# A change to a kernel

A Trainium2 kernel in raw Bass for eight cores. Each change is traced through the code before it is run; then its result is given, and at the end why.

## The inputs

From the reference program:

~~~python
D_MODEL = 1024
BATCH = 8
SEQ = 2048
DEPTH = 2
DEC_BATCH = 128
DEC_SEQ = 8
PAST_LEN = 16384
PAGE_SIZE = 128
LRU_WIDTH = 3 * D_MODEL // 2
LRU_BLOCKS = 8
LRU_BLOCK = LRU_WIDTH // LRU_BLOCKS
LRU_CONV = 4
LRU_C = 8.0
GLA_HEADS = 4
GLA_DK = D_MODEL // (2 * GLA_HEADS)
GLA_DV = D_MODEL // GLA_HEADS
GLA_RANK = 16
GLA_TAU = 16.0
GLA_CHUNK = 64
D_FF = ((8 * D_MODEL // 3 + 127) // 128) * 128
FFN_CONV = 3
NORM_EPS = 1e-6
IN_SIZES = (LRU_WIDTH, LRU_WIDTH, GLA_HEADS * GLA_DK, GLA_HEADS * GLA_DK, GLA_HEADS * GLA_DV,
            GLA_HEADS * GLA_DV, GLA_RANK, D_MODEL, D_MODEL)
N_IN = sum(IN_SIZES)
kernel_name = "hybrid_rglru_gla_convffn_adaln_step"
def setup_inputs(seed: int = 0) -> dict:
    key = jax.random.key(seed)
    ks = iter(jax.random.split(key, 40))
    f32 = jnp.float32
    def nrm(shape, scale=1.0):
        return jax.random.normal(next(ks), shape, f32) * scale
    D = D_MODEL
    a0 = jax.random.uniform(next(ks), (DEPTH, LRU_WIDTH), f32, 0.9, 0.999)
    s = a0 ** (1.0 / LRU_C)
    lam = jnp.log(s) - jnp.log1p(-s)
    return {
        'x_prompt': nrm((BATCH, SEQ, D)),
        'x_sample': nrm((DEC_BATCH, DEC_SEQ, D)),
        'c_prompt': nrm((BATCH, D)),
        'c_sample': nrm((DEC_BATCH, D)),
        'state_lru_h': nrm((DEPTH, DEC_BATCH, LRU_WIDTH)),
        'state_lru_conv': nrm((DEPTH, DEC_BATCH, LRU_CONV - 1, LRU_WIDTH)),
        'state_gla': nrm((DEPTH, DEC_BATCH, GLA_HEADS, GLA_DK, GLA_DV)),
        'state_ffn_conv': nrm((DEPTH, DEC_BATCH, FFN_CONV - 1, D_FF)),
        'ada_w': nrm((DEPTH, D, 6 * D), 0.3 * D ** -0.5),
        'ada_b': nrm((DEPTH, 6 * D), 0.01),
        'norm_mix_g': 1.0 + nrm((DEPTH, D), 0.02),
        'norm_ffn_g': 1.0 + nrm((DEPTH, D), 0.02),
        'w_in': nrm((DEPTH, D, N_IN), D ** -0.5),
        'lru_conv_w': nrm((DEPTH, LRU_CONV, LRU_WIDTH), LRU_CONV ** -0.5),
        'lru_conv_b': nrm((DEPTH, LRU_WIDTH), 0.01),
        'lru_wa': nrm((DEPTH, LRU_BLOCKS, LRU_BLOCK, LRU_BLOCK), LRU_BLOCK ** -0.5),
        'lru_ba': nrm((DEPTH, LRU_WIDTH), 0.01),
        'lru_wx': nrm((DEPTH, LRU_BLOCKS, LRU_BLOCK, LRU_BLOCK), LRU_BLOCK ** -0.5),
        'lru_bx': nrm((DEPTH, LRU_WIDTH), 0.01),
        'lru_lambda': lam,
        'gla_w_lr': nrm((DEPTH, GLA_RANK, GLA_HEADS * GLA_DK), GLA_RANK ** -0.5),
        'gla_b_lr': nrm((DEPTH, GLA_HEADS * GLA_DK), 0.01),
        'gla_norm_g': 1.0 + nrm((DEPTH, GLA_DV), 0.02),
        'w_branch_a': nrm((DEPTH, LRU_WIDTH, D), LRU_WIDTH ** -0.5),
        'w_branch_b': nrm((DEPTH, GLA_HEADS * GLA_DV, D), (GLA_HEADS * GLA_DV) ** -0.5),
        'w_out': nrm((DEPTH, D, D), D ** -0.5),
        'ffn_w_up': nrm((DEPTH, D, 2 * D_FF), D ** -0.5),
        'ffn_conv_w': nrm((DEPTH, FFN_CONV, D_FF), FFN_CONV ** -0.5),
        'ffn_conv_b': nrm((DEPTH, D_FF), 0.01),
        'ffn_w_down': nrm((DEPTH, D_FF, D), D_FF ** -0.5),
        'final_norm_g': 1.0 + nrm((D,), 0.02),
    }
~~~

## The kernel

This version passes the check below. Parts that the changes do not touch are left out, as marked.

~~~python
import numpy as np
from contextlib import ExitStack
import concourse.bass as bass
import concourse.mybir as mybir
from concourse.bass_utils import run_bass_kernel_spmd
F32 = mybir.dt.float32
BF16 = mybir.dt.bfloat16
AF = mybir.ActivationFunctionType
ALU = mybir.AluOpType
MUL, ADD = ALU.mult, ALU.add
NCORES = 8
D = 1024
# ... lines 13 to 18 left out
V_ADAB, V_GMIX, V_GFFN, V_LCW, V_LCB, V_LBA, V_LBX, V_LLAM, V_BLR, V_FCW, V_FCB, V_GFIN, NV = \
    0, 48, 56, 64, 112, 124, 136, 148, 160, 164, 230, 252, 260
GROUPS = [(0, 6, False), (6, 6, False), (12, 4, True)]
NG = len(GROUPS)
NMAX = 768
# ... lines 24 to 27 left out
GN = [768, 768, 640]
# ... lines 29 to 47 left out
    def up(self, *key):
        assert key not in self.now, key
        self.n += self.step
        self.now[key] = self.n
        return self.sem, self.step
    def mark(self, *key):
        self.now[key] = self.n
    def at(self, *key):
        if self.book.final:
            return self.sem, self.known[key]
        return self.sem, self.step
class Ring:
    def __init__(self, tiles):
        self.tiles, self.i, self.free, self.place, self.was = tiles, 0, [None] * len(tiles), {}, {}
    def give(self, key, sig, *done):
        self.give_at(self.i % len(self.tiles), key, sig, *done)
        self.i += 1
    def give_at(self, i, key, sig, *done):
# ... lines 66 to 68 left out
        self.free[i] = (sig, done)
# ... lines 70 to 74 left out
class Banks:
    RANGES = {"X": (0, 1, 2), "L": (3, 4), "G": (5, 6, 7), "H": (3, 5, 6, 7), "all": range(8), "out": range(6), "dn": range(4)}
    def __init__(self, tiles):
        self.tiles, self.free, self.place, self.i = tiles, [None] * len(tiles), {}, {}
    def take(self, name, key, sig, *done):
# ... lines 80 to 82 left out
        return self.take_bank(nums[i % len(nums)], key, sig, *done)
    def take_bank(self, i, key, sig, *done):
        was, self.free[i] = self.free[i], (sig, done)
# ... lines 86 to 106 left out
def program(book):
# ... lines 108 to 112 left out
    dx = [din("x%d" % g, (128, 8, GN[g])) for g in range(NG)]
    dcT = din("cT", (128, 8, 17))
    dvec = din("vec", (2, 128, NV))
# ... lines 116 to 140 left out
    with ExitStack() as ctx:
        def sb(name, shape, dt=F32):
            return ctx.enter_context(nc.sbuf_tensor(name, list(shape), dt))
        def sig(name, step=1):
            return Sig(book, ctx, nc, name, step)
        xTf = sb("xT", (128, 8 * NMAX))
        xT = xTf[:, :].rearrange("p (k n) -> p k n", n=NMAX)
# ... lines 148 to 155 left out
        actT = [U[:, 0:22 * n].rearrange("p (c n) -> p c n", n=n) for n in GN]
        smpT = U[:, 17920:17920 + 1536].bitcast(F32)
        slab_t = [sb("slab%d" % i, (128, 4096), BF16)[:, :] for i in range(5)]
        GF = sb("GF", (128, 16 * WMAX), BF16)
        gf_t = [GF[:, i * 2 * WMAX:(i + 1) * 2 * WMAX].bitcast(F32) for i in range(8)]
        xb_t = [sb("xb%d" % i, (128, WMAX), BF16)[:, :] for i in range(6)]
        kes_t = [sb("kes%d" % i, (128, 512), BF16)[:, :] for i in range(2)]
        atm_t = [sb("atm%d" % i, (128, 512), BF16)[:, :] for i in range(2)]
        ONB = sb("ONB", (128, 3 * 1024), BF16)
        on_t = [ONB[:, i * 1024:(i + 1) * 1024] for i in range(3)]
        QD = [[R2[:, h * n:(h + 1) * n] for h in range(4)] for n in GN]
        KD = [[R2[:, (4 + h) * n:(5 + h) * n] for h in range(4)] for n in GN]
        og1_t, modg_t = GF[:, 0:4096], GF[:, 4096:6144]
        scg_t = [R2[:, i * 2048:(i + 1) * 2048] for i in range(3)]
        l_t = [xTf[:, i * WMAX:(i + 1) * WMAX] for i in range(16)] + \
              [R2[:, 6144 + i * 2 * WMAX:6144 + (i + 1) * 2 * WMAX].bitcast(F32) for i in range(8)]
        kee = sb("kee", (128, 512), BF16)
        km_t = [sb("km%d" % i, (128, 512), BF16)[:, :] for i in range(2)]
        s0f_t = [GF[:, i * 1024:(i + 1) * 1024].bitcast(F32).rearrange("p (s v) -> p s v", v=256) for i in range(4)]
        qdm_t = [GF[:, 4096 + i * 512:4608 + i * 512].rearrange("p (s t) -> p s t", t=32) for i in range(2)]
        os_t = [GF[:, 5120 + i * 512:5632 + i * 512].bitcast(F32) for i in range(2)] + \
               [U[:, 19456 + i * 512:19968 + i * 512].bitcast(F32) for i in range(2)]
        s0b_t = [R2[:, 5120 + i * 512:5120 + (i + 1) * 512].rearrange("p (s v) -> p s v", v=256) for i in range(2)] + \
                [U[:, 20992:21504].rearrange("p (s v) -> p s v", v=256)]
        vec = [sb("vecs%d" % l, (128, NV)) for l in range(2)]
        gn = [sb("gns%d" % l, (128, 256)) for l in range(2)]
        der = [sb("der%d" % l, (128, 52)) for l in range(2)]
        cT = gf_t[1][:, 0:136].rearrange("p (k s) -> p k s", s=17)
        scT = sb("scT", (128, 8, 17), BF16)
        modT = [sb("modT%d" % l, (128, 48, 17)) for l in range(2)]
        A1 = [sb("A1_%d" % l, (128, 8, 17)) for l in range(2)]
        A2 = [sb("A2_%d" % l, (128, 8, 17)) for l in range(2)]
        S32 = [sb("S32_%d" % l, (128, 4, 256)) for l in range(2)]
        Sbf = [sb("Sbf%d" % l, (128, 4, 256), BF16) for l in range(2)]
        HS = [sb("HS%d" % l, (128, 12)) for l in range(2)]
        HH = [[sb("HH%d_%d" % (l, i), (128, 8, 3), BF16) for i in range(2)] for l in range(2)]
        LHo = sb("LHo", (128, 12, 3))
        FHo = sb("FHo", (128, 22, 2))
        identf = gf_t[0][:, 0:128]
        identb = sb("identb", (128, 128), BF16)
        onesb = sb("onesb", (128, 128), BF16)
        maskP = sb("maskP", (128, 128))
        maskS = sb("maskS", (128, 128))
        M16 = sb("M16", (128, 16))
        M4 = sb("M4", (128, 4))
        Rp = sb("Rp", (128, WMAX))
        lrT = sb("lrT", (16, NMAX), BF16)
        wlri = [sb("wlri%d" % l, (128, 8, 16), BF16) for l in range(2)]
        wlr = sb("wlr", (16, 512), BF16)
        lhs_t = smpT[:, 0:192].rearrange("p (c s) -> p c s", s=16)
        lcs_t = smpT[:, 192:768].rearrange("p (c s j) -> p c s j", s=16, j=3)
        ONF = ONB[:, :].bitcast(F32)
        fcs_t = ONF[:, 0:704].rearrange("p (c s j) -> p c s j", s=16, j=2)
        fco_t = ONF[:, 704:1408].rearrange("p (c s j) -> p c s j", s=16, j=2)
        Dt = sb("Dt", (128, 4, 6))
        Ds = sb("Ds", (128, 4, 16))
        hz = sb("hz", (128, 16))
        ssq = sb("ssq", (128, 24))
        junk = sb("junk", (128, 256), BF16)
        warm = sb("warm", (128, 64))
        epsc = sb("epsc", (128, 1))
        banks = Banks([ctx.enter_context(nc.psum_tensor("ps%d" % i, [128, 512], F32))[:, :] for i in range(8)])
        konst = sig("konst")
        in_vec, in_c, in_lri, in_wlr = sig("in_vec", 16), sig("in_c", 16), sig("in_lri", 16), sig("in_wlr", 16)
        in_x = [sig("in_x%d" % k, 16) for k in range(8)]
        re_x = [sig("re_x%d" % k, 16) for k in range(8)]
        st_x, st_y = sig("st_x", 16), sig("st_y", 16)
        in_lc, in_fc = sig("in_lc", 16), sig("in_fc", 16)
        out_lc, out_fc, out_S, out_p = sig("out_lc", 16), sig("out_fc", 16), sig("out_S", 16), sig("out_p", 16)
        landed = [sig("landed%d" % i, 16) for i in range(5)]
        landed_og, landed_mod = sig("landed_og", 16), sig("landed_mod", 16)
        landed_mg = [sig("landed_mg%d" % i, 16) for i in range(3)]
        s0_in = [sig("s0_in%d" % i, 16) for i in range(4)]
        s0_out = [sig("s0_out%d" % i, 16) for i in range(4)]
        set_act, set_dve = sig("set_act"), sig("set_dve")
        mod_pe, mod_dve = sig("mod_pe"), sig("mod_dve")
        nrm_pe, nrm_act, nrm_dve, halo = sig("nrm_pe"), sig("nrm_act"), sig("nrm_dve"), sig("halo")
        gla_pe, gla_act, gla_dve, gla_pool = sig("gla_pe"), sig("gla_act"), sig("gla_dve"), sig("gla_pool")
        lru_pe, lru_act, lru_dve, lru_pool = sig("lru_pe"), sig("lru_act"), sig("lru_dve"), sig("lru_pool")
        mrg_pe, mrg_act, mrg_dve = sig("mrg_pe"), sig("mrg_act"), sig("mrg_dve")
        prj_pe, prj_dve = sig("prj_pe"), sig("prj_dve")
        ffn_pe, ffn_act, ffn_dve = sig("ffn_pe"), sig("ffn_act"), sig("ffn_dve")
        def smp(g):
            return GROUPS[g][2]
        def ntile(g):
            return GROUPS[g][1] + (1 if smp(g) else 0)
        def unit(u):
            return u // 2, u % 2
        TA = [{2: [0], 3: [1], 4: [2], 5: [3], 6: [4], 7: [5]}] * 2 + [{2: [0], 3: [1], 4: [2], 5: [3]}]
        TN = [{4: [0], 5: [1], 6: [2], 7: [3], 8: [4, 5]}] * 2 + [{4: [0], 5: [1], 6: [2], 7: [3], 8: [4]}]
        GATES = [{6: [0], 7: [1]}] * 2 + [{8: [0, 1]}]
        SH = {3: [0], 4: [1], 5: [2], 6: [3]}
        def og_items(g, u):
            if smp(g):
                return [(4 * (u - 2) + cc, b) for cc in range(4) for b in range(2)] if u in (2, 3) else []
            return [(4 * (u % 2) + cc, u // 2 - 1) for cc in range(4)] if 1 < u < 6 else []
        def mods_br(l, g, u):
            if g or u > 5:
                return []
            places = ["", "g", "gDDBB", "g", "gCCEE", "g"]
            h = (8, 10)[l] + sum(len(s) for s in places[:u])
            return [(h + i, x) for i, x in enumerate(places[u])]
        def tiles_at(g, u):
            return TA[g].get(u, [])
        def next_tile(g, u):
            return TA[g].get(u + 1, [])
        def merge_order():
            return [(0, 0), (1, 0), (0, 1), (1, 1)] + [(m, b) for m in range(2, 8) for b in range(2)]
        def heads_s(g, u):
            return SH.get(u, []) if smp(g) else []
        def up_items():
            first = [(f, b) for b in range(2) for f in range(4)]
            return first + [(f, b) for f in range(4, 22) for b in range(2)]
        def dn_order():
            return [(mo, b) for mo in range(5) for b in range(2)] + [(mo, b) for b in range(2) for mo in range(5, 8)]
        def next_norm(l, g):
            return (1, g, 0) if l == 0 else (1, g, 2)
        slabs = Ring([(slab_t[i], landed[i]) for i in range(5)])
        scgs = Ring([(scg_t[i], landed_mg[i]) for i in range(3)])
        modgs = Ring([(modg_t, landed_mod)])
        mod_at = {}
        gfs = Ring(gf_t)
        xbs = Ring(xb_t)
        kess, atms, ons, kms, qdms = Ring(kes_t), Ring(atm_t), Ring(on_t), Ring(km_t), Ring(qdm_t)
        s0fs = Ring([(s0f_t[i], s0_in[i], s0_out[i]) for i in range(4)])
        s0bs = Ring(s0b_t)
        Ts, Ms, Is, Gs, XCs = Ring(l_t[0:4]), Ring(l_t[4:8]), Ring(l_t[8:12]), Ring(l_t[12:16] + l_t[22:23]), Ring(l_t[16:22])
        xps = Ring([l_t[23][:, 0:192], l_t[23][:, 192:384]])
        def place_norm(l, g, which, order=None, blocks=range(2)):
# ... lines 285 to 398 left out
            for j in range(12):
                for (lm, h) in mods_at("ffn", l, g, j, 12):
                    scgs.give(("mod", lm, h), mod_pe, lm, h)
                    mod_at[(lm, h)] = (scgs, ("mod", lm, h), 0)
            if l == 0:
                place_norm(1, g, 0, dn_order())
            else:
                if g + 1 < NG:
                    place_norm(0, g + 1, 0)
                place_norm(1, g, 2, dn_order())
        for g in range(NG):
            for l in range(2):
                place(l, g)
        def proj(e, out, wv, col0, src, c0, w, kc=8):
            for k in range(kc):
                mm = e.matmul(out[:, :w], lhsT=wv[:, k, col0:col0 + 128], rhs=src[:, k, c0:c0 + w], start=k == 0, stop=k == kc - 1)
            return mm
        def slab(name, l, g):
            if name == "og1" and not smp(g):
                return og1_t, landed_og.at(l, g)
            t, land = slabs.of(name, l, g)
            return t, land.at(name, l, g)
        def pool_setup(e):
            e.memset(identf, 1.0).then_inc(*konst.up("i0"))
            e.wait_ge(*konst.at("i0"))
            e.affine_select(out=identf, in_=identf, pattern=[[1, 128]], compare_op=ALU.is_equal,
                            fill=0.0, base=0, channel_multiplier=-1).then_inc(*konst.up("i1"))
            e.memset(onesb[:], 1.0).then_inc(*konst.up("ones"))
            e.memset(maskP[:], 1.0).then_inc(*konst.up("p0"))
            e.memset(maskS[:], 1.0).then_inc(*konst.up("s0"))
            e.memset(M16[:], 1.0).then_inc(*konst.up("m0"))
            e.memset(Rp[:], 1.0).then_inc(*konst.up("rp0"))
            e.memset(epsc[:], EPS).then_inc(*konst.up("eps"))
            e.wait_ge(*konst.at("eps"))
            e.tensor_copy(out=identb[:], in_=identf).then_inc(*konst.up("ib"))
            e.affine_select(out=maskP[:], in_=maskP[:], pattern=[[1, 128]], compare_op=ALU.is_ge,
                            fill=0.0, base=0, channel_multiplier=-1).then_inc(*konst.up("p1"))
            mS3 = v3(maskS[:], 8)
            e.affine_select(out=mS3, in_=mS3, pattern=[[-8, 16], [0, 8]], compare_op=ALU.is_ge,
                            fill=0.0, base=0, channel_multiplier=1).then_inc(*konst.up("s1"))
            e.affine_select(out=M16[:], in_=M16[:], pattern=[[-8, 16]], compare_op=ALU.is_ge,
                            fill=0.0, base=0, channel_multiplier=1).then_inc(*konst.up("m1"))
            e.memset(v3(Rp[:], 128)[:, :, 0:1], 0.0).then_inc(*konst.up("rp1"))
            e.wait_ge(*konst.at("m1"))
            e.affine_select(out=mS3, in_=mS3, pattern=[[8, 16], [0, 8]], compare_op=ALU.is_ge,
                            fill=0.0, base=7, channel_multiplier=-1).then_inc(*konst.up("s2"))
            e.affine_select(out=M16[:], in_=M16[:], pattern=[[8, 16]], compare_op=ALU.is_ge,
                            fill=0.0, base=7, channel_multiplier=-1).then_inc(*konst.up("m2"))
            e.wait_ge(*konst.at("m2"))
            e.tensor_tensor(out=M4[:], in0=M16[:, 0:4], in1=M16[:, 4:8], op=ADD).then_inc(*konst.up("q1"))
            e.wait_ge(*konst.at("q1"))
            e.tensor_tensor(out=M4[:], in0=M4[:], in1=M16[:, 8:12], op=ADD).then_inc(*konst.up("q2"))
            e.wait_ge(*konst.at("q2"))
            e.tensor_tensor(out=M4[:], in0=M4[:], in1=M16[:, 12:16], op=ADD).then_inc(*konst.up("q3"))
            e.affine_select(out=mS3, in_=mS3, pattern=[[8, 16], [1, 8]], compare_op=ALU.is_ge,
                            fill=0.0, base=0, channel_multiplier=-1).then_inc(*konst.up("s3"))
            for l in range(2):
                e.memset(S32[l][:], 0.0).then_inc(*konst.up("S", l))
                e.memset(Sbf[l][:], 0.0).then_inc(*konst.up("Sb", l))
                e.memset(HS[l][:], 0.0).then_inc(*konst.up("HS", l))
                for i in range(2):
                    e.memset(HH[l][i][:], 0.0).then_inc(*konst.up("HH", l, i))
# ... lines 461 to 483 stand in the diff
                e.tensor_scalar(out=der[l][:, 12:24], in0=der[l][:, 0:12], scalar1=-8.0, scalar2=None, op0=MUL).then_inc(*set_dve.up("m8", l))
                e.tensor_scalar(out=der[l][:, 24:28], in0=vec[l][:, V_BLR:V_BLR + 4], scalar1=-1.0, scalar2=None, op0=MUL)
                e.tensor_scalar(out=der[l][:, 28:40], in0=vec[l][:, V_LBA:V_LBA + 12], scalar1=0.5, scalar2=None, op0=MUL)
                e.tensor_scalar(out=der[l][:, 40:52], in0=vec[l][:, V_LBX:V_LBX + 12], scalar1=0.5, scalar2=None, op0=MUL)
                e.wait_ge(*set_dve.at("m8", l))
                e.tensor_scalar(out=der[l][:, 0:12], in0=der[l][:, 0:12], scalar1=-4.0, scalar2=None, op0=MUL).then_inc(*set_dve.up("der", l))
        def pool_slab(e, name, l, g, src, n):
            t, land = slabs.of(name, l, g)
            wait_if(e, slabs.before(name, l, g))
            e.dma_start(out=t[:, 0:n], in_=src).then_inc(*land.up(name, l, g))
        def pool_mod_first(e):
            for h in (4, 5, 6, 7, 0, 1, 2, 3):
                pool_mod(e, 0, h)
        def pool_mod(e, l, h):
            ring, key, half = mod_at[(l, h)]
            t, land = ring.of(*key)
            if half == 0:
                wait_if(e, ring.before(*key))
            e.dma_start(out=t[:, 2048 * half:2048 * half + 2048], in_=dada[l, h]).then_inc(*land.up("mod", l, h))
        def pe_mod(e, l, h, name="all"):
            pe_mods(e, l, [h], name)
        def pe_mods(e, l, hs, name):
            if hs[0] == 4 and l == 0:
                e.wait_ge(*set_act.at("sc"))
            ps, was = banks.take(name, ("mods", l, hs[0]), mod_dve, l, hs[-1])
            wait_if(e, was)
            for i, h in enumerate(hs):
                ring, key, half = mod_at[(l, h)]
                t, land = ring.of(*key)
                e.wait_ge(*land.at("mod", l, key[2] if ring is not slabs else key[2] + 1))
                wv = slab_k(t[:, 2048 * half:2048 * half + 2048], 8, 256)
                pv = ps[:, 34 * i:34 * i + 34].rearrange("p (m s) -> p m s", s=17)
                mod_in[(l, h)] = pv, hs[-1]
                for mi in range(2):
                    for k in range(8):
                        mm = e.matmul(pv[:, mi, :], lhsT=wv[:, k, mi * 128:(mi + 1) * 128], rhs=scT[:, k, :], start=k == 0, stop=k == 7)
                mm.then_inc(*mod_pe.up(l, h))
        mod_in = {}
        def dve_mod(e, l, h):
            pv, last = mod_in[(l, h)]
            e.wait_ge(*mod_pe.at(l, last))
            e.tensor_tensor(out=modT[l][:, 2 * h:2 * h + 2, :], in0=pv, in1=bc3(vec[l][:, V_ADAB + 2 * h:V_ADAB + 2 * h + 2], 17),
                            op=ADD).then_inc(*mod_dve.up(l, h, "whole"))
            if 8 <= h < 12:
                e.wait_ge(*mod_dve.at(l, h, "whole"))
                e.tensor_scalar(out=modT[l][:, 2 * h:2 * h + 2, :], in0=modT[l][:, 2 * h:2 * h + 2, :], scalar1=0.5, scalar2=None,
                                op0=MUL).then_inc(*mod_dve.up(l, h))
            else:
                mod_dve.mark(l, h)
            if h in (7, 19):
                i = 0 if h == 7 else 1
                At, sc_off, gcol = ((A1[l], 8, V_GMIX), (A2[l], 32, V_GFFN))[i]
                e.wait_ge(*mod_dve.at(l, h))
                e.tensor_scalar(out=At[:], in0=modT[l][:, sc_off:sc_off + 8, :], scalar1=1.0, scalar2=None, op0=ADD).then_inc(*mod_dve.up(l, "one", i))
                e.wait_ge(*mod_dve.at(l, "one", i))
                e.tensor_tensor(out=At[:], in0=At[:], in1=bc3(vec[l][:, gcol:gcol + 8], 17), op=MUL).then_inc(*mod_dve.up(l, "fin", i))
        def sp_x(e, g):
            for k in range(8):
                if k == 0:
# ... lines 543 to 548 stand in the diff
                t, land = slabs.of("mod", 0, 2)
                e.wait_ge(*land.at("mod", 0, 3))
            for k in range(8):
                e.dma_start(out=xT[:, k, c0:c0 + w], in_=dx[0][:, k, c0:c0 + w]).then_inc(*in_x[k].up(0, b))
        def sp_store_x(e, g):
            for (mo, b) in dn_order():
                c0, w = BLOCKS[g][b][0:2]
                e.wait_ge(*prj_dve.at(0, g, "dn", mo, b))
                e.dma_start(out=xsc[g][:, mo, c0:c0 + w], in_=xT[:, mo, c0:c0 + w]).then_inc(*st_x.up(g, mo, b))
        def sp_reload_x(e, l, g):
            e.wait_ge(*lru_dve.at(l, g, "yA", 7, 2))
            if l == 1:
                e.wait_ge(*st_x.at(g, 7, 1))
            for k in range(8):
                e.wait_ge(*mrg_dve.at(l, g, "add", max(k - 1, 0), 1))
                e.dma_start(out=xT[:, k, 0:GN[g]], in_=(dx if l == 0 else xsc)[g][:, k, :]).then_inc(*re_x[k].up(l, g))
        def sp_store_y(e, g):
            for b in range(2):
                c0, w = BLOCKS[g][b][0:2]
                for k in range(8):
                    e.wait_ge(*nrm_dve.at(1, g, 2, "y", b, k))
                    e.dma_start(out=oy[g][:, k, c0:c0 + w], in_=xT[:, k, c0:c0 + w]).then_inc(*st_y.up(g, b, k))
        def x_of(l, which, g):
            return x2T if (l, which) == (0, 0) and g > 0 else xT
        def x_ready(l, g, which, k, b):
            if which == 1:
                return prj_dve.at(l, g, "out", k, b)
            if which == 0 and l == 0:
                return in_x[k].at(g, b)
            return prj_dve.at(0 if which == 0 else 1, g, "dn", k, b)
        def pe_ss(e, l, g, which, b, k, bank):
            w = BLOCKS[g][b][1]
            if k == 0:
                done = (nrm_dve, l, g, 2, "y", b, 7) if which == 2 else (nrm_dve, l, g, which, "free", b)
                ss, was = banks.take_bank(bank, ("ss", l, g, which, b), *done)
                wait_if(e, was)
            ss = banks.of("ss", l, g, which, b)
            e.wait_ge(*nrm_act.at(l, g, which, "sq", b, k))
            e.matmul(ss[:, :w], lhsT=onesb[:], rhs=xbs.of("sq", l, g, which, b, k)[:, :w], start=k == 0, stop=k == 7).then_inc(*nrm_pe.up(l, g, which, b, k))
        def act_sq(e, l, g, which, b, k):
            c0, w = BLOCKS[g][b][0:2]
            wait_if(e, xbs.before("sq", l, g, which, b, k))
            e.wait_ge(*x_ready(l, g, which, k, b))
            e.activation(out=xbs.of("sq", l, g, which, b, k)[:, :w], in_=x_of(l, which, g)[:, k, c0:c0 + w],
                         func=AF.Square).then_inc(*nrm_act.up(l, g, which, "sq", b, k))
        def act_rs(e, l, g, which, b):
            w = BLOCKS[g][b][1]
            ss = banks.of("ss", l, g, which, b)
            e.wait_ge(*nrm_pe.at(l, g, which, b, 7))
            e.activation(out=ss[:, :w], in_=ss[:, :w], func=AF.Ln, scale=1.0 / D, bias=epsc[:, 0:1]).then_inc(*nrm_act.up(l, g, which, "ln", b))
            e.wait_ge(*nrm_act.at(l, g, which, "ln", b))
            e.activation(out=ss[:, :w], in_=ss[:, :w], func=AF.Exp, scale=-0.5).then_inc(*nrm_act.up(l, g, which, "rs", b))
        def dve_t(e, l, g, which, b, k):
            At = (A1, A2)[which][l]
            c0, w, pw, sw = BLOCKS[g][b]
            rs = banks.of("ss", l, g, which, b)
            if k == 0:
                if g == 0:
                    e.wait_ge(*mod_dve.at(l, "fin", which))
                e.wait_ge(*nrm_act.at(l, g, which, "rs", b))
            wait_if(e, gfs.before("t", l, g, which, b, k))
            t = e.scalar_tensor_tensor(out=gfs.of("t", l, g, which, b, k)[:, :pw], in0=x_of(l, which, g)[:, k, c0:c0 + pw], scalar=At[:, k, 0:1],
                                       in1=rs[:, :pw], op0=MUL, op1=MUL)
            t.then_inc(*nrm_dve.up(l, g, which, "t", b, k))
            if k == 7:
                if not sw:
                    nrm_dve.mark(l, g, which, "free", b)
                    return
                for k2 in range(8):
                    tmp = gfs.of("ts", l, g, which, k2)
                    t3 = v3(tmp[:, :sw], 8)
                    wait_if(e, gfs.before("ts", l, g, which, k2))
                    op = e.tensor_tensor(out=tmp[:, :sw], in0=x_of(l, which, g)[:, k2, c0 + pw:c0 + w], in1=rs[:, pw:w], op=MUL)
                    op.then_inc(*nrm_dve.up(l, g, which, "ts", k2))
                    if k2 == 7:
                        nrm_dve.mark(l, g, which, "free", b)
                    e.wait_ge(*nrm_dve.at(l, g, which, "ts", k2))
                    e.tensor_tensor(out=t3, in0=t3, in1=bc3(At[:, k2, 1:17], 8), op=MUL).then_inc(*nrm_dve.up(l, g, which, "ta", k2))
                    e.wait_ge(*nrm_dve.at(l, g, which, "ta", k2))
                    e.tensor_tensor(out=v3(hT[:, k2, 3 + c0 + pw:3 + c0 + w], 8), in0=t3, in1=bc3(modT[l][:, 24 * which + k2, 1:17], 8),
                                    op=ADD).then_inc(*nrm_dve.up(l, g, which, "hs", k2))
        def act_h(e, l, g, which, b, k):
            c0, w, pw, sw = BLOCKS[g][b]
            pl, pg, pw_ = (l, g, 0) if which == 1 else (0, g, 1) if l == 1 else (1, g - 1, 1)
            if (b, k) == (1, 0) and 0 <= pg < NG - 1:
                e.wait_ge(*halo.at(pl, pg, pw_, "out"))
            e.wait_ge(*nrm_dve.at(l, g, which, "t", b, k))
            if (l, g, which) == (0, 0, 0):
                e.wait_ge(*mod_dve.at(0, k // 2))
            e.activation(out=hT[:, k, 3 + c0:3 + c0 + pw], in_=gfs.of("t", l, g, which, b, k)[:, :pw], func=AF.Identity,
                         bias=modT[l][:, 24 * which + k, 0:1]).then_inc(*nrm_act.up(l, g, which, "h", b, k))
        def h_ready(e, l, g, which, b):
            e.wait_ge(*nrm_act.at(l, g, which, "h", b, 7))
            if BLOCKS[g][b][3]:
# ... lines 643 to 645 left out
        def dve_y(e, g, b, k):
# ... lines 647 to 650 left out
            xs = xT[:, k, c0:c0 + w]
            e.scalar_tensor_tensor(out=xs, in0=xs, scalar=vec[1][:, V_GFIN + k:V_GFIN + k + 1], in1=rs[:, :w],
                                   op0=MUL, op1=MUL).then_inc(*nrm_dve.up(1, g, 2, "y", b, k))
        def pool_halo(e, l, g, which, *old_done):
# ... lines 655 to 659 left out
            else:
                e.wait_ge(*konst.at("HH", l, which))
# ... lines 662 to 708 left out
        def act_lg(e, l, g, b, h):
# ... lines 710 to 713 left out
            e.activation(out=e1[:, :w], in_=banks.of("lg", l, g, b, h)[:, :w], func=AF.Exp, scale=-1.0, bias=der[l][:, 24 + h:25 + h]).then_inc(*gla_act.up(l, g, "e1", b, h))
# ... lines 715 to 794 left out
        def act_og(e, l, g, items):
            for (c, b) in items:
                c0, w = BLOCKS[g][b][0:2]
                e.wait_ge(*gla_pe.at(l, g, "og", c, b))
                e.activation(out=yBT[g][:, c, c0:c0 + w], in_=banks.of("og", l, g, c, b)[:, :w],
                             func=AF.Silu).then_inc(*gla_act.up(l, g, "og", c, b))
# ... lines 801 to 823 left out
            e.tensor_tensor(out=v3(atms.of(l, g, t)[:, :], 128), in0=v3(banks.of("at", l, g, t), 128), in1=bcm(m[:], 4),
                            op=MUL).then_inc(*gla_dve.up(l, g, "atm", t))
# ... lines 826 to 902 left out
                e.scalar_tensor_tensor(out=on[:, h * 256:(h + 1) * 256], in0=O, scalar=ssq[:, po + 8 + h:po + 9 + h], in1=gn[l][:], op0=MUL, op1=MUL).then_inc(*gla_dve.up(l, g, "on", t, h))
# ... lines 904 to 1049 left out
        def dve_conv(e, l, g, u, chunks=range(3)):
            g3, b = unit(u)
            c0, w, pw, sw = BLOCKS[g][b]
            cw = vec[l][:, V_LCW:V_LCW + 48]
            for ci in chunks:
# ... lines 1055 to 1061 left out
                e.tensor_scalar(out=xc[:, :w], in0=ps[:, 3:3 + w], scalar1=cw[:, 36 + c:37 + c], scalar2=vec[l][:, V_LCB + c:V_LCB + c + 1],
# ... lines 1063 to 1095 left out
        def act_tanh(e, l, g, u):
            g3, b = unit(u)
            w = BLOCKS[g][b][1]
            dr = der[l]
# ... lines 1100 to 1106 left out
        def act_exps(e, l, g, u, after=None):
            g3, b = unit(u)
            w = BLOCKS[g][b][1]
            dr = der[l]
# ... lines 1111 to 1385 left out
        def pe_G(e, l, g, m, name="all"):
# ... lines 1387 to 1407 left out
        def pe_merge(e, l, g):
# ... lines 1409 to 1412 left out
            for (m, b) in merge_order():
# ... lines 1414 to 1417 left out
                PA, was = banks.take("all", ("A", l, g, m, b), mrg_dve, l, g, "A", m, b)
# ... lines 1419 to 1425 left out
                PB, was = banks.take("all", ("B", l, g, m, b), mrg_dve, l, g, "B", m, b)
# ... lines 1427 to 1466 left out
        def dve_resid(e, l, g, name, mo, b, gate_off):
# ... lines 1468 to 1472 left out
            xs = xT[:, mo, c0:c0 + pw]
            op = e.scalar_tensor_tensor(out=xs, in0=ps[:, :pw], scalar=modT[l][:, gate_off + mo, 0:1], in1=xs, op0=MUL, op1=ADD)
            if sw:
                tmp = kes_t[mo % 2][:, 0:2 * sw].bitcast(F32)
                xs = xT[:, mo, c0 + pw:c0 + w]
# ... lines 1478 to 1549 left out
        def pe_up(e, l, g):
            for i, (f, b) in enumerate(up_items()):
# ... lines 1552 to 1558 left out
                UG, was = banks.take("all", ("ug", l, g, f, b), ffn_dve, l, g, "taps", f, b)
                wait_if(e, was)
                proj(e, UG, tiled_view(t, 0, ci, 8), 0, hT, c0 + 1, w + 2).then_inc(*ffn_pe.up(l, g, "ug", f, b))
                UV, was = banks.take("all", ("uv", l, g, f, b), ffn_dve, l, g, "act", f, b)
# ... lines 1563 to 1567 left out
        def act_up(e, l, g):
            items = up_items()
            for i in range(len(items) + 1):
                if i < len(items):
# ... lines 1572 to 1577 left out
                    e.activation(out=cv[:, :w], in_=ps[:, 2:2 + w], func=AF.Identity, scale=vec[l][:, V_FCW + 44 + f:V_FCW + 45 + f],
                                 bias=vec[l][:, V_FCB + f:V_FCB + f + 1]).then_inc(*ffn_act.up(l, g, "tap", f, b))
# ... lines 1580 to 1588 left out
                if i > 0:
# ... lines 1590 to 1593 left out
                    e.activation(out=cv[:, :w], in_=cv[:, :w], func=AF.Silu).then_inc(*ffn_act.up(l, g, "silu", f, b))
        def dve_up(e, l, g):
            items = up_items()
            cw = vec[l][:, V_FCW:V_FCW + 66]
# ... lines 1598 to 1674 left out
                for b in range(2):
                    act_sq(e, *nn, b, mo)
                if ahead and mo < 4:
                    for i in range(4):
                        act_h(e, 0, g + 1, 0, mo // 2, 4 * (mo % 2) + i)
            for mo in range(5, 8):
                act_sq(e, *nn, 0, mo)
            act_sq(e, *nn, 1, 5)
            act_rs(e, *nn, 0)
            if l == 0:
                for k in range(4):
                    act_h(e, *nn, 0, k)
            act_sq(e, *nn, 1, 6)
            if l == 0:
                for k in range(4, 8):
                    act_h(e, *nn, 0, k)
            act_sq(e, *nn, 1, 7)
        def dve_dn(e, l, g):
            ahead = l == 1 and g + 1 < NG
            for mo in range(5):
                for b in range(2):
                    dve_resid(e, l, g, "dn", mo, b, 40)
                if ahead and mo < 4:
                    for i in range(4):
                        dve_t(e, 0, g + 1, 0, mo // 2, 4 * (mo % 2) + i)
                if mo < 3:
                    for (lm, h) in mods_at("ffn", l, g, 9 + mo, 12):
                        dve_mod(e, lm, h)
            for mo in range(5, 8):
                dve_resid(e, l, g, "dn", mo, 0, 40)
            dve_resid(e, l, g, "dn", 5, 1, 40)
            for i in range(2):
                for k in range(4):
                    if l == 0:
                        dve_t(e, 1, g, 0, 0, 4 * i + k)
                    else:
                        dve_y(e, g, 0, 4 * i + k)
                dve_resid(e, l, g, "dn", 6 + i, 1, 40)
        def sp_ffn_in(e, l, g):
            if smp(g):
                e.wait_ge(*gla_pe.at(l, g, "yt", ntile(g) - 1))
                e.dma_start(out=ONF[:, 0:704], in_=dfc[l].rearrange("p c s j -> p (c s j)")).then_inc(*in_fc.up(l))
        def sp_ffn_out(e, l, g):
            if smp(g):
                e.wait_ge(*ffn_act.at(l, g, "fc", 21))
                e.dma_start(out=ofcs[l], in_=fco_t).then_inc(*out_fc.up(l))
                e.wait_ge(*ffn_dve.at(l, g, "taps", 21, 1))
                e.dma_start(out=ofcp[l], in_=FHo[:]).then_inc(*out_p.up("fc", l))
        def run_pe(e):
            e.wait_ge(*konst.at("all"))
            for h in (4, 5, 6, 7):
                pe_mod(e, 0, h)
            for k in range(8):
                pe_ss(e, 0, 0, 0, 0, k, 4)
            for h in (0, 1, 2, 3):
                pe_mod(e, 0, h)
            for g in range(NG):
                for l in range(2):
                    pe_branches(e, l, g)
                    pe_merge(e, l, g)
                    pe_out(e, l, g)
                    pe_up(e, l, g)
# ... lines 1737 to 1748 stand in the diff
                    act_merge(e, l, g)
                    act_out(e, l, g)
                    act_up(e, l, g)
# ... lines 1752 to 1764 stand in the diff
                    dve_merge(e, l, g)
                    dve_out(e, l, g)
                    dve_up(e, l, g)
                    dve_dn(e, l, g)
            for k in range(8):
                dve_y(e, NG - 1, 1, k)
        def pool_rs(e, g):
            if smp(g):
                e.wait_ge(*gla_dve.at(1, g - 1, "cum", 1, 3))
                e.memset(Rp[:, 256:384], 1.0).then_inc(*halo.up("R1"))
                e.wait_ge(*halo.at("R1"))
                e.memset(v3(Rp[:, 256:384], 8)[:, :, 0:1], 0.0).then_inc(*halo.up("Rs"))
        def pool_wlr(e, l, g):
            if (l, g) != (0, 0):
                pl, pg = (0, g) if l == 1 else (1, g - 1)
                e.wait_ge(*gla_pe.at(pl, pg, "lg", 1, 3))
            e.dma_start(out=wlr[:], in_=dwlr[l]).then_inc(*in_wlr.up(l, g))
        def run_pool(e):
            pool_setup(e)
            pool_mod_first(e)
            for l in range(2):
                e.dma_start(out=wlri[l][:], in_=dwlri[l].rearrange("p (k n) -> p k n", n=16)).then_inc(*in_lri.up(l))
            pool_wlr(e, 0, 0)
            pool_halo(e, 0, 0, 0)
            for name, src, n in (("xl0", dwxl[0, 0], 3968), ("q", dwqv[0, 0], 4096), ("k", dwqv[0, 1], 4096),
                                 ("gl0", dwgl[0, 0], 3968), ("v0", dwqv[0, 2], 4096)):
                pool_slab(e, name, 0, 0, src, n)
            pool_halo_keep(e, 0, 0, 0)
            for g in range(NG):
                for l in range(2):
                    pool_branches(e, l, g)
                    pool_merge(e, l, g)
                    if (l, g) != (1, NG - 1):
                        pool_wlr(e, *((1, g) if l == 0 else (0, g + 1)))
                    if l == 1 and g + 1 < NG:
# ... lines 1800 to 1805 stand in the diff
            for g in range(NG):
                for l in range(2):
                    if smp(g):
                        if l == 1:
                            e.wait_ge(*out_lc.at("c", 0))
                        else:
                            e.wait_ge(*prj_pe.at(1, g - 1, "out", 7, 1))
                        e.dma_start(out=smpT[:, 0:192], in_=dlh[l].rearrange("p c s -> p (c s)")).then_inc(*in_lc.up("lh", l))
                        e.dma_start(out=smpT[:, 192:768], in_=dlc[l].rearrange("p c s j -> p (c s j)")).then_inc(*in_lc.up("lc", l))
                        sp_sample(e, l, g)
                    sp_reload_x(e, l, g)
                    sp_branches_out(e, l, g)
                    sp_ffn_in(e, l, g)
                    if l == 1 and g + 1 < NG:
                        sp_x(e, g + 1)
                    sp_ffn_out(e, l, g)
                    if l == 0:
                        sp_store_x(e, g)
                sp_store_y(e, g)
            e.wait_ge(*st_y.at(NG - 1, 1, 7))
            for q in range(4, 8):
                for l in range(2):
                    e.wait_ge(*s0fs.of(l, 3, q)[2].at(l, 3, q))
            e.wait_ge(*out_lc.at("c", 1))
            e.wait_ge(*out_fc.at(1))
            e.wait_ge(*out_S.at(1, 3))
            e.wait_ge(*out_p.at("fc", 1))
        block = ctx.enter_context(nc.Block())
        @block.tensor
        def _(e):
            run_pe(e)
        @block.scalar
        def _(e):
            run_act(e)
        @block.vector
        def _(e):
            run_dve(e)
        @block.gpsimd
        def _(e):
            run_pool(e)
        @block.sync
        def _(e):
            run_sp(e)
    return nc
def build_nc():
    book = Book()
    program(book)
    book.final = True
    return program(book)
_CACHE = {}
def _fm(a, nchunks):
    a = np.asarray(a)
    lead = a.shape[:-1]
    a = a.reshape(lead + (nchunks, 128))
    nd = a.ndim
    perm = (nd - 1, nd - 2) + tuple(range(nd - 2))
    return np.ascontiguousarray(a.transpose(perm))
def kernel(x_prompt, x_sample, c_prompt, c_sample, state_lru_h, state_lru_conv, state_gla, state_ffn_conv,
           ada_w, ada_b, norm_mix_g, norm_ffn_g, w_in, lru_conv_w, lru_conv_b, lru_wa, lru_ba, lru_wx, lru_bx,
           lru_lambda, gla_w_lr, gla_b_lr, gla_norm_g, w_branch_a, w_branch_b, w_out, ffn_w_up, ffn_conv_w,
           ffn_conv_b, ffn_w_down, final_norm_g):
    f32 = np.float32
# ... lines 1868 to 1870 left out
    vec = np.zeros((2, 128, NV), f32)
    for l in range(2):
        vec[l, :, V_ADAB:V_ADAB + 48] = np.asarray(ada_b[l], f32).reshape(48, 128).T
        vec[l, :, V_GMIX:V_GMIX + 8] = np.asarray(norm_mix_g[l], f32).reshape(8, 128).T
        vec[l, :, V_GFFN:V_GFFN + 8] = np.asarray(norm_ffn_g[l], f32).reshape(8, 128).T
        vec[l, :, V_LCW:V_LCW + 48] = np.asarray(lru_conv_w[l], f32).reshape(4, 12, 128).transpose(2, 0, 1).reshape(128, 48)
        vec[l, :, V_LCB:V_LCB + 12] = np.asarray(lru_conv_b[l], f32).reshape(12, 128).T
        vec[l, :, V_LBA:V_LBA + 12] = np.asarray(lru_ba[l], f32).reshape(12, 128).T
        vec[l, :, V_LBX:V_LBX + 12] = np.asarray(lru_bx[l], f32).reshape(12, 128).T
        vec[l, :, V_LLAM:V_LLAM + 12] = np.asarray(lru_lambda[l], f32).reshape(12, 128).T
        vec[l, :, V_BLR:V_BLR + 4] = np.asarray(gla_b_lr[l], f32).reshape(4, 128).T
        vec[l, :, V_FCW:V_FCW + 66] = np.asarray(ffn_conv_w[l], f32).reshape(3, 22, 128).transpose(2, 0, 1).reshape(128, 66)
        vec[l, :, V_FCB:V_FCB + 22] = np.asarray(ffn_conv_b[l], f32).reshape(22, 128).T
        vec[l, :, V_GFIN:V_GFIN + 8] = np.asarray(final_norm_g, f32).reshape(8, 128).T
# ... lines 1885 to 1910 left out
    up = retile(ffn_w_up).reshape(2, 22, 2, 128, 1024).transpose(0, 1, 3, 2, 4)
# ... lines 1912 to 1914 left out
    shared = {
        "vec": vec, "gn": gnb,
# ... lines 1917 to 1930 left out
    for c in range(NCORES):
# ... lines 1932 to 1941 left out
        m["cT"] = _fm(call, 8)
# ... lines 1943 to 1977 left out
~~~

## The check

Each version is built for the chip and then run in the instruction-level simulator with its race detector on. The run must end, and the outputs must be finite and agree with the reference within bounds. A version can fail by a data race, a semaphore race, a deadlock, NaN or inf, wrong values, a read of memory that it has not written, or a refusal by the build. The simulator fills memory that was never written with NaN and refuses most reads of bytes that still belong to an earlier tile.

## Change 1, to the kernel above

~~~diff
--- before.py
+++ after.py
@@ -461,23 +461,22 @@
             e.wait_ge(*konst.at("HH", 1, 1))
             e.memset(warm[:], 0.0).then_inc(*konst.up("all"))
         def sp_setup(e):
-            e.dma_start(out=cT, in_=dcT).then_inc(*in_c.up("c"))
             for l in range(2):
-                e.dma_start(out=vec[l][:], in_=dvec[l]).then_inc(*in_vec.up("vec", l))
+                if l == 1:
+                    e.dma_start(out=vec[l][:], in_=dvec[l]).then_inc(*in_vec.up("vec", l))
                 e.dma_start(out=gn[l][:], in_=dgn[l]).then_inc(*in_vec.up("gn", l))
-        def act_setup(e):
+        def act_c(e):
             e.wait_ge(*konst.at("all"))
             e.wait_ge(*in_c.at("c"))
             e.activation(out=scT[:], in_=cT, func=AF.Silu).then_inc(*set_act.up("sc"))
+        def act_setup(e):
             e.wait_ge(*in_vec.at("gn", 1))
             for l in range(2):
                 e.activation(out=der[l][:, 0:12], in_=vec[l][:, V_LLAM:V_LLAM + 12], func=AF.Exp, scale=-1.0).then_inc(*set_act.up("exp", l))
             for l in range(2):
                 e.wait_ge(*set_act.at("exp", l))
                 e.activation(out=der[l][:, 0:12], in_=der[l][:, 0:12], func=AF.Ln, bias=1.0).then_inc(*set_act.up("ln", l))
-            e.wait_ge(*set_dve.at("der", 1))
         def dve_setup(e):
-            e.wait_ge(*konst.at("all"))
             e.wait_ge(*in_vec.at("gn", 1))
             for l in range(2):
                 e.wait_ge(*set_act.at("ln", l))
@@ -543,6 +542,9 @@
                     e.wait_ge(*prj_pe.at(1, g - 1, "out", 7, 1))
                 e.dma_start(out=x2T[:, k, 0:GN[g]], in_=dx[g][:, k, :]).then_inc(*in_x[k].up(g, 0))
                 in_x[k].mark(g, 1)
+        def sp_c(e):
+            e.dma_start(out=cT, in_=dcT).then_inc(*in_c.up("c"))
+            e.dma_start(out=vec[0][:], in_=dvec[0]).then_inc(*in_vec.up("vec", 0))
         def sp_x_first(e, b):
             c0, w = BLOCKS[0][b][0:2]
             if b == 1:
@@ -1737,12 +1739,14 @@
                     pe_dn(e, l, g)
             pe_ss(e, 1, NG - 1, 2, 1, 7, 4)
         def run_act(e):
-            act_setup(e)
+            act_c(e)
             for k in range(8):
                 act_sq(e, 0, 0, 0, 0, k)
             act_rs(e, 0, 0, 0, 0)
+            act_setup(e)
             for k in range(8):
                 act_h(e, 0, 0, 0, 0, k)
+            e.wait_ge(*set_dve.at("der", 1))
             for g in range(NG):
                 for l in range(2):
                     act_branches(e, l, g)
@@ -1752,13 +1756,15 @@
                     act_dn(e, l, g)
             act_rs(e, 1, NG - 1, 2, 1)
         def run_dve(e):
-            dve_setup(e)
+            e.wait_ge(*konst.at("all"))
+            e.wait_ge(*in_vec.at("vec", 0))
             for h in (4, 5, 6, 7):
                 dve_mod(e, 0, h)
             for k in range(8):
                 dve_t(e, 0, 0, 0, 0, k)
             for h in (0, 1, 2, 3):
                 dve_mod(e, 0, h)
+            dve_setup(e)
             for g in range(NG):
                 for l in range(2):
                     dve_branches(e, l, g)
@@ -1800,6 +1806,7 @@
                         pool_rs(e, g + 1)
                     pool_ffn(e, l, g)
         def run_sp(e):
+            sp_c(e)
             sp_x_first(e, 0)
             sp_setup(e)
             sp_x_first(e, 1)
~~~

### Trace

1. The hunks in order.
- Hunk 1: `sp_setup` loses the `cT` load and the `vec[0]` load. `act_c` is split off (`konst`, `in_c`, `scT`). `act_setup` loses its `set_dve.at("der", 1)` wait, and `dve_setup` loses its `konst.at("all")` wait.
- Hunk 2: new `sp_c` issues `cT` on `in_c` and `vec[0]` on `in_vec`.
- Hunk 3: `run_act` calls `act_c` first and `act_setup` after `act_rs`. The `der` wait moves behind the eight `act_h`.
- Hunk 4: `run_dve` opens with `konst.at("all")` and `in_vec.at("vec", 0)`. `dve_setup` moves behind `dve_mod` 0 to 3.
- Hunk 5: `run_sp` calls `sp_c` before `sp_x_first(e, 0)`.

2. Counts on `in_vec`. It is `sig("in_vec", 16)`, and `up` adds the step at each call. The SP order is `sp_c`, `sp_x_first(e, 0)`, `sp_setup`.
- `("vec", 0)` = 16, from `sp_c`.
- `("gn", 0)` = 32: at l = 0 the `vec` load is skipped.
- `("vec", 1)` = 48.
- `("gn", 1)` = 64.

The old code waited only at `in_vec.at("gn", 1)` = 64, the sum of all four DMAs. That value is reached only when every one has landed. The remaining waits in `act_setup` and `dve_setup` still ask for 64.

3. The new wait `e.wait_ge(*in_vec.at("vec", 0))` asks for 16. Does anything hold the other three increments back until the `vec[0]` DMA has completed?
- Between `sp_c` and `sp_setup` stands `sp_x_first(e, 0)`.
- Its one wait, `land.at("mod", 0, 3)`, is under `if b == 1:`. For b = 0 it issues eight DMAs on `in_x[0..7]` and waits on nothing.
- `sp_setup` has no wait before `gn[0]`, `vec[1]` or `gn[1]`.

So four DMAs can be in flight on `in_vec` together. The Trainium skill, "DMA: Bandwidth & Descriptors", states that completion is not FIFO per issuing engine. It also states that with two DMAs in flight on one semaphore, the later one's engine completions can fill the count before the earlier one has landed. For example, 15 increments from `vec[0]` plus one from `gn[0]` make 16. The wait at 16 can therefore be met by different increments.

4. Does the preceding wait order it? `konst.at("all")` counts GpSimd memsets and selects only, and no Pool instruction in `pool_setup` waits on `in_vec`. It delays the Vector engine but ties nothing to the `vec[0]` DMA.

5. What the wait guards. `dve_mod(e, 0, 4)` reads `vec[0][:, 8:10]` after `mod_pe.at(0, 4)`. At h = 7 it reads columns 14:16 and `V_GMIX` 48:56, and at h = 3 columns 6:8. The chain behind `mod_pe` runs through `set_act.at("sc")`, `in_c`, `konst`, and the slab's `landed` semaphore, none of which involves `in_vec`. The 64 wait on the Vector engine now comes only in `dve_setup`, after all eight `dve_mod` calls. The read of `vec[0]` rests on the ambiguous wait alone, so a data race on `vec[0]` follows from it, later in program order.

6. Is there a cycle between ScalarE and VectorE?
- ScalarE runs `act_c`, `act_sq`, `act_rs`, `act_setup`, then `act_h`. `act_setup` needs `in_vec` 64 and its own `"exp"` counts.
- `act_h` k needs `nrm_dve` `"t"` k and `mod_dve.at(0, k // 2)`: k = 0 needs h = 0, and k = 7 needs h = 3.
- VectorE runs mods 4 to 7, then `dve_t`, which needs `"rs"`, raised before `act_setup`. Mods 0 to 3 follow.
- `dve_t` takes `gfs` slots from a ring of 8, one per k. The placement in `place_norm` is left out.
- `dve_setup` needs `"ln"`, which is raised before `act_h`. ScalarE's `"der", 1` wait comes after `act_h`.

Every wait has its producer upstream, and the printed lines close no loop.

7. The removed waits.
- `konst.at("all")` reappears at the head of `run_dve` and stays in `act_c`. That covers `epsc` in `act_rs`.
- The `der` wait still precedes `act_branches`, where `act_lg`, `act_tanh` and `act_exps` read `der`. `act_sq`, `act_rs` and `act_h` do not read `der`.
- In `act_setup`, each Ln waits on its own `"exp"`, and `dve_setup` reads `der` after `"ln"`.

8. `cT` aliases `gf_t[1]` and `identf` is `gf_t[0]`, so the earlier `cT` load touches disjoint bytes. `in_c` has one DMA, value 16, which is unambiguous. `dve_t` overwrites `gf_t[1]` only after `"rs"`, and TensorE's first matmul waited on `"sc"`, so the Silu read finished first. No operand, shape or allocation changes, so the build has no new ground for refusal.

9. Weighing. The one fault found is the wait for 16 on `in_vec` while three more DMAs raise that semaphore unordered. It comes at the second instruction of `run_dve`, before the read of `vec[0]` it fails to protect. The data race ranks second. The forecast is a semaphore race.

Verdict before the run: it fails with a semaphore race (chance of passing: 10 in 100).

### Result

The version failed with a semaphore race.

~~~text
SemaphoreRace: DVE (I-28726) waits for semaphore $101 in_vec >= 16, which can be met by SP (I-39567) (incremented it to 16) and also by SP (I-39578) (incremented it to 64): on hardware the wait may pass after either.
~~~

## Trying a fix

Step 3 found this: I-39567 is the `vec[0]` load bringing `in_vec` to 16, I-39578 the `gn[1]` load bringing it to 64. `vec[0]` needs its own semaphore, which `act_setup` must also await, because 48 on `in_vec` will then omit `vec[0]`.

~~~diff
--- before.py
+++ after.py
@@ -218,4 +218,5 @@
         konst = sig("konst")
         in_vec, in_c, in_lri, in_wlr = sig("in_vec", 16), sig("in_c", 16), sig("in_lri", 16), sig("in_wlr", 16)
+        in_vec0 = sig("in_vec0", 16)
         in_x = [sig("in_x%d" % k, 16) for k in range(8)]
         re_x = [sig("re_x%d" % k, 16) for k in range(8)]
@@ -471,4 +472,5 @@
             e.activation(out=scT[:], in_=cT, func=AF.Silu).then_inc(*set_act.up("sc"))
         def act_setup(e):
+            e.wait_ge(*in_vec0.at("vec", 0))
             e.wait_ge(*in_vec.at("gn", 1))
             for l in range(2):
@@ -545,5 +547,5 @@
         def sp_c(e):
             e.dma_start(out=cT, in_=dcT).then_inc(*in_c.up("c"))
-            e.dma_start(out=vec[0][:], in_=dvec[0]).then_inc(*in_vec.up("vec", 0))
+            e.dma_start(out=vec[0][:], in_=dvec[0]).then_inc(*in_vec0.up("vec", 0))
         def sp_x_first(e, b):
             c0, w = BLOCKS[0][b][0:2]
@@ -1758,5 +1760,5 @@
         def run_dve(e):
             e.wait_ge(*konst.at("all"))
-            e.wait_ge(*in_vec.at("vec", 0))
+            e.wait_ge(*in_vec0.at("vec", 0))
             for h in (4, 5, 6, 7):
                 dve_mod(e, 0, h)
~~~

`in_vec0` has one DMA, so 16 means that `vec[0]` has landed. `in_vec` keeps three DMAs and both its printed waits ask for 48, their sum. VectorE awaits `in_vec0` before `dve_mod`, ScalarE before its Exp. SP issues that load without waiting, so no cycle arises. One semaphore is added. The remaining risk is a left-out reader of `vec[0]` or a fault that the first message hid, which looks small. Chance of passing: 90 in 100.

The patched version failed with a semaphore race.

~~~text
SemaphoreRace: SP (I-39581) increments semaphore 106:in_x0 from 16 to 32 and is not ordered after Activation (I-21624)'s wait for it >= 16, which can be met by SP (I-39569) (incremented it to 16) and also by this update: on hardware the wait may pass after either.
~~~

### A second try, on top of the first

The first fault is gone; another that it hid now shows. `act_sq` on ScalarE (I-21624) awaits `in_x0` at 16, raised by `sp_x_first(e, 0)` (I-39569); `sp_x_first(e, 1)` raises it from 16 to 32 (I-39581). Its one wait, `land.at("mod", 0, 3)`, names neither that wait nor block 0's loads. Before the change `cT` followed those loads on SP, so an order likely ran from them through `in_c`. Calling `sp_c` first set the fault off: `in_c` no longer follows the block 0 loads. The repair must order block 1's increment after the counted one. All eight `in_x` share the slip, so SP should await each at 16 there; restoring the old load order would undo the change.

~~~diff
--- before.py
+++ after.py
@@ -553,4 +553,6 @@
                 t, land = slabs.of("mod", 0, 2)
                 e.wait_ge(*land.at("mod", 0, 3))
+                for k in range(8):
+                    e.wait_ge(*in_x[k].at(0, 0))
             for k in range(8):
                 e.dma_start(out=xT[:, k, c0:c0 + w], in_=dx[0][:, k, c0:c0 + w]).then_inc(*in_x[k].up(0, b))
~~~

With the eight waits, every block 1 increment of `in_x` comes after the 16 that ScalarE counted, so its wait can be met in one way only. SP waits on loads it issued itself earlier, which need no later SP instruction, so no cycle arises, and no count changes. The risk left is another order that leaned on `in_c` coming after the block 0 loads, in left-out lines or elsewhere; none shows in print. Chance of passing: 84 in 100.

The patched version passed the check.

The pass confirms that both reported races are gone and that SP's waits cause no deadlock; nothing ran on a chip. The patch cures the second fault, though it adds order: block 1's loads cannot start until all eight block 0 loads have landed. A semaphore for each block 1 load would remove the fault without that order. The second try says that the repair "must" order block 1's increment after the counted one; ordering it after ScalarE's wait would also do. The try guessed at left-out slab placements, so "set the fault off" is not proven. It also did not weigh that the change moved `act_setup`, with its wait for `in_vec` loads issued after block 0's, from before `act_sq` to after `act_rs`.

## Why change 1 failed

The Trainium skill, "DMA: Bandwidth & Descriptors", gives the first rule: completion is not FIFO per issuing engine, so a wait below the sum of the DMAs in flight names no particular load. Before the change the printed waits on `in_vec` asked for the full sum.

The second rule concerns an increment that a wait did not count. It is safe when ordered after that wait, or after the increments that the wait counted. Block 1's x loads raise the semaphores on which ScalarE counts block 0's, and after the change neither order held. The original passed; what made ScalarE's waits safe there is not shown.

On a chip, `dve_mod` could read `vec[0]` before it lands, and `act_sq` could read an x block before it lands (neither was run).

The trace in hindsight. Step 3 decided the first fault, on step 2's counts.

Step 4 is false in "counts GpSimd memsets and selects only": `konst` also counts one `tensor_copy` ("ib") and three `tensor_tensor` ("q1" to "q3"). Its conclusion stands.

The trace missed the second fault. Step 1 noted that `sp_c` now precedes `sp_x_first(e, 0)`, and step 3 named `in_x`, but no step asked what orders block 1's increments after ScalarE's waits. Step 9 therefore weighed one fault where there were two.

In the patched version a wait on `in_vec0` precedes `dve_mod`, which closes step 5's race on `vec[0]`. That version ends, which settles step 6's cycle doubt for the simulator.

Steps 6 and 8 rested on the left-out `place_norm` for the `gfs` slots. Step 7 rested on left-out bodies for the `der` reads in `act_tanh` and `act_exps`.

To carry over. When a change adds an earlier wait on a semaphore that several DMAs increment, list the running counts and check that every increment which the awaited value does not count is ordered after the wait, or after the increments that it does count. If a load moves to another semaphore or to another place in its queue, recheck every waiter on the semaphores concerned, and every increment that was ordered only through the old place. Do the same when a wait moves.
